# A change to a kernel

A Trainium2 kernel in Tile. Each change is traced through the code before it is run; then its result is given, and at the end why.

## The inputs

From the reference program:

~~~python
D_MODEL = 1024
BATCH = 1
SEQ = 1024
DEPTH = 1
DEC_BATCH = 1
DEC_SEQ = 32
PAST_LEN = 1024
CHUNK = 64
Q_BLOCK = 128
H_A = 8
D_NOPE = 64
D_ROPE = 32
D_VA = 64
D_CQ = 256
D_CKV = 256
ROPE_BASE = 10000.0
H_B = 4
D_HB = 64
W_B = H_B * 2 * D_HB
D_MIX = H_A * D_VA + W_B
D_IN = D_CQ + D_CKV + D_ROPE + 3 * W_B
D_FF = 2816
CONV_W = 3
D_PLE = 256
ALPHA = (2 * DEPTH) ** 0.25
BETA = (8 * DEPTH) ** -0.25
EPS = 1e-5
kernel_name = "hymba_mla_diffattn_convglu_stream_step"
_first_inputs = setup_inputs
_narrow_inputs = setup_inputs
~~~

The reference program's inputs, by name, type and shape:

~~~text
x_prompt: float32 [1, 1024, 1024]
x_sample: float32 [1, 32, 1024]
cache_ckv: float32 [1, 1, 1024, 256]
cache_krope: float32 [1, 1, 1024, 32]
cache_diff_k: float32 [1, 1, 1024, 4, 2, 64]
cache_diff_v: float32 [1, 1, 1024, 4, 128]
state_ffn_conv: float32 [1, 1, 2, 5632]
p_prompt: float32 [1, 1, 1024, 256]
p_sample: float32 [1, 1, 32, 256]
w_in: float32 [1, 1024, 2080]
g_cq: float32 [1, 256]
w_uq: float32 [1, 256, 768]
g_ckv: float32 [1, 256]
w_uk: float32 [1, 256, 512]
w_uv: float32 [1, 256, 512]
lambda_q1: float32 [1, 64]
lambda_k1: float32 [1, 64]
lambda_q2: float32 [1, 64]
lambda_k2: float32 [1, 64]
g_subln: float32 [1, 128]
w_o: float32 [1, 1024, 1024]
ln1_g: float32 [1, 1024]
ln1_b: float32 [1, 1024]
w_up: float32 [1, 1024, 5632]
conv_w: float32 [1, 3, 5632]
conv_b: float32 [1, 5632]
w_down: float32 [1, 2816, 1024]
ln2_g: float32 [1, 1024]
ln2_b: float32 [1, 1024]
w_ple_gate: float32 [1, 1024, 1024]
b_ple_gate: float32 [1, 1024]
w_ple_proj: float32 [1, 256, 1024]
~~~

## The kernel

This version passes the check below. Parts that the changes do not touch are left out, as marked.

~~~python
import math
from contextlib import ExitStack
import concourse.bass as bass
import concourse.tile as tile
from concourse import mybir
from concourse._compat import with_exitstack
F32 = mybir.dt.float32
F32R = mybir.dt.float32r
AF = mybir.ActivationFunctionType
ALU = mybir.AluOpType
AX = mybir.AxisListType
D = 1024
SEQ = 1024
DEC = 32
H_A = 8
H_B = 4
D_FF = 2816
NF = D_FF // 128
ALPHA = 2.0 ** 0.25
EPS = 1e-5
LAM_INIT = 0.8 - 0.6 * math.exp(-0.3 * 0)
SCALE_A = 96.0 ** -0.5
SCALE_B = 64.0 ** -0.5
BIG = 3.0e38
T = 1058
S0 = 1026
NB = ((0, 354), (354, 352), (706, 352))
TOK = [(t * 128, 128) for t in range(8)] + [(S0, DEC)]
@with_exitstack
def layer(ctx: ExitStack, tc: tile.TileContext, a, o):
    nc = tc.nc
    PE, ACT, DVE, POOL, SP = nc.tensor, nc.scalar, nc.vector, nc.gpsimd, nc.sync
    cpool = ctx.enter_context(tc.tile_pool(name="cpool", bufs=1))
    G = ctx.enter_context(tc.tile_pool(name="G", bufs=8))
    WP = ctx.enter_context(tc.tile_pool(name="WP", bufs=6))
    SL = ctx.enter_context(tc.tile_pool(name="SL", bufs=4))
    ST = ctx.enter_context(tc.tile_pool(name="ST", bufs=2))
    SM = ctx.enter_context(tc.tile_pool(name="SM", bufs=4))
    PM = ctx.enter_context(tc.tile_pool(name="PM", bufs=4, space=bass.MemoryType.PSUM))
    PD = ctx.enter_context(tc.tile_pool(name="PD", bufs=2, space=bass.MemoryType.PSUM))
    uid = [0]
    def nm(s):
        uid[0] += 1
        return f"{s}{uid[0]}"
    def gtile(shape, dt=F32R):
        return G.tile(shape, dt, tag="g", name=nm("g"))
    def pair(shape=(128, 2, T), dt=F32R):
        return WP.tile(list(shape), dt, tag="w", name=nm("w"))
    def slab(shape=(128, T), dt=F32):
        return SL.tile(list(shape), dt, tag="s", name=nm("s"))
    def stg(shape=(128, T)):
        return ST.tile(list(shape), F32, tag="t", name=nm("t"))
    def pm(shape=(128, 512)):
        return PM.tile(list(shape), F32, tag="m", name=nm("pm"))
    def pd(shape=(128, 1024)):
        return PD.tile(list(shape), F32, tag="d", name=nm("pd"))
    def small(n, dt=F32, tag=None, bufs=None):
        return SM.tile([128, n], dt, tag=tag or f"sm{n}", name=nm("sm"), bufs=bufs)
    def f(ap):
        return ap.bitcast(F32)
    def sub(eng, out, x, y):
        eng.tensor_tensor(out, x, y, ALU.subtract)
    def split(hi, lo, src, eng=None):
        ACT.copy(hi, src)
        sub(eng or DVE, lo, src, f(hi))
    gate = [None]
    def held(ins):
        if gate[0] is not None:
            tc.add_manual_dep(
                ins.ins,
                gate[0].ins.name,
                mybir.DependencyInfo(mybir.DependencyClass.NoSync, mybir.DependencyReason.DATA),
                reason="not ahead of its phase",
            )
        return ins
    def load(dst, src):
        return held(SP.dma_start(dst, src))
    def zero(ap):
        return held(POOL.memset(ap, 0.0))
    def scale(eng, out, x, s):
        return eng.tensor_scalar(out, x, s, 0.0, ALU.mult, ALU.add)
    def wload(srcs, n, eng=None):
        st = stg()
        for off, width, src in srcs:
            v = st[:, off : off + width]
            if len(src.shape) == 3:
                v = v.rearrange("p (a b) -> p a b", a=src.shape[1])
            load(v, src)
        w = pair()
        split(w[:, 0, :n], w[:, 1, :n], st[:, :n], eng)
        return w
    def three(ps, pairs):
        last = len(pairs) - 1
        for i, (sh, sl, mh, ml) in enumerate(pairs):
            PE.matmul(ps, sh, mh, start=(i == 0), stop=False)
            PE.matmul(ps, sh, ml, start=False, stop=False)
            PE.matmul(ps, sl, mh, start=False, stop=(i == last))
    def sample_rows(ps, st, wk, K, N):
        for k in range(K):
            hi, lo = wk(k)
            PE.matmul(ps[: 2 * DEC, :N], st(k), hi, start=(k == 0), stop=False)
            PE.matmul(ps[: 2 * DEC, :N], st(k), lo, start=False, stop=(k == K - 1))
    def compact(tiles, nk):
        d = small(512, F32R, tag="sam", bufs=1)[:, : nk * 64].rearrange("p (k h c) -> p k h c", k=nk, h=2)
        for i, g in enumerate(tiles):
            kk = min(2, nk - 2 * i)
            ACT.copy(d[:, 2 * i : 2 * i + kk], f(g[:, :kk, :, S0:T]))
        return d.rearrange("p k h c -> p k (h c)")
    def srow():
        return small(512, tag="srow", bufs=2)
    ident = cpool.tile([128, 128], F32, name="ident")
    SP.dma_start(ident, a["c_id"])
    neghalf = cpool.tile([128, 1], F32, name="neghalf")
    POOL.memset(neghalf, -0.5)
    def rstd(out, var, n, scale):
        v = small(n)
        w = v[: out.shape[0], :n]
        DVE.tensor_scalar(w, var, scale, EPS, ALU.mult, ALU.add)
        POOL.tensor_tensor(out, w, neghalf[: out.shape[0], 0:1].to_broadcast([out.shape[0], n]), ALU.pow)
# ... lines 120 to 123 left out
    def x_in(t):
        c0, n = TOK[t]
        st = stg()
        load(st[:n, :D], a["x_p"][c0 : c0 + n, :] if t < 8 else a["x_s"][:, :])
        for q in range(2):
            ps = pm((128, 4, 128))
            for j in range(4):
                k = 4 * q + j
                PE.transpose(ps[:, j, :n], st[:n, k * 128 : (k + 1) * 128], ident[:n, :n])
            for i in range(2):
                d = xT[2 * q + i]
                split(d[:, :, 0, c0 : c0 + n], d[:, :, 1, c0 : c0 + n], ps[:, 2 * i : 2 * i + 2, :n])
    def xs(k, hl, c0, n):
        return xT[k // 2][:, k % 2, hl, c0 : c0 + n]
    def feat_w(c):
        return wload([(0, 1024, w_in[:, :, c : c + 128])], 1024)
    def feat_block(w, dst, b):
        wv = w[:, :, :1024].rearrange("p h (k c) -> p h k c", k=8)
        c0, n = NB[b]
        ps = pm()
        three(ps[:, :n], [(wv[:, 0, k], wv[:, 1, k], xs(k, 0, c0, n), xs(k, 1, c0, n)) for k in range(8)])
        ACT.copy(dst[:, c0 : c0 + n], ps[:, :n])
# ... lines 146 to 174 left out
    def tok_tile(t, wk, N, out):
        c0, n = TOK[t]
        ps = pm()
        if t < 8:
            three(ps[:, :N], [(xs(k, 0, c0, n), xs(k, 1, c0, n), *wk(k)) for k in range(8)])
            out(ps[:, :N])
        else:
            sample_rows(ps, lambda k: xsam[:, k], wk, 8, N)
            s = srow()
            ACT.copy(s[:DEC, :N], ps[DEC : 2 * DEC, :N])
            DVE.tensor_tensor(s[:DEC, :N], ps[:DEC, :N], s[:DEC, :N], ALU.add)
            out(s[:DEC, :N])
    rows_s = cpool.tile([DEC, 1024], F32, name="rows_s", tag="x4")
# ... lines 188 to 198 left out
    def latent(t, which):
        def out_c(ps):
            n = ps.shape[0]
            junk = srow()
            ss = small(2)
            ACT.activation(junk[:n, :256], ps[:, :256], AF.Square, accum_out=ss[:n, 0:1])
            rstd(ss[:n, 1:2], ss[:n, 0:1], 1, 1.0 / 256.0)
            d = (cc[:, t] if t < 8 else cc_s)[:, which * 256 : (which + 1) * 256]
            DVE.scalar_tensor_tensor(d, ps[:, :256], ss[:n, 1:2], gbc[:n, which], ALU.mult, ALU.mult)
            if which:
                ACT.copy(kraw[:n, t], ps[:, 256:288])
                SP.dma_start(o["ckv_p"][t * 128 : (t + 1) * 128, :] if t < 8 else o["ckv_s"], d)
# ... lines 211 to 214 left out
    for t in range(9):
        tok_tile(t, lambda k: tuple(wc2[k // 3][:, hl, (k % 3) * 288 : (k % 3 + 1) * 288] for hl in (0, 1)), 288, latent(t, 1))
    kr = cpool.tile([128, 9, 32], F32, name="kr")
    x1, x2, co, si = kraw[:, :, :16], kraw[:, :, 16:], rt[:, :, :16], rt[:, :, 16:]
# ... lines 219 to 227 left out
    for t in range(9):
        tok_tile(t, lambda k: tuple(wc[k // 4][:, hl, (k % 4) * 256 : (k % 4 + 1) * 256] for hl in (0, 1)), 256, latent(t, 0))
    lam = cpool.tile([128, 1], F32, name="lam")
    lvs = stg()
# ... lines 232 to 234 left out
    ls = cpool.tile([128, 4], F32, name="ls")
# ... lines 236 to 239 left out
    DVE.tensor_tensor(lam, ls[:, 3:4], ls[:, 2:3], ALU.subtract)
    DVE.tensor_scalar(lam, lam, -LAM_INIT, None, ALU.add)
    g8 = cpool.tile([128, 128], F32, name="g8")
    load(g8, a["g_subln"].to_broadcast([128, 128]))
    scale(POOL, g8, g8, 1.0 - LAM_INIT)
    def dk_rows(t):
        c0, n = TOK[t]
        ps = pm((128, 4, 128))
        for h in range(4):
            PE.transpose(ps[:n, h], dk[:, h, c0 : c0 + n], ident)
        s = srow()
        ACT.copy(s[:n], ps[:n].rearrange("p h c -> p (h c)"))
        SP.dma_start(o["dk_p"][c0 : c0 + n, :] if t < 8 else o["dk_s"], s[:n])
    mixB = dq
    col = cpool.tile([128, 4], F32, name="col")
    load(col, a["c_col"])
    coef = cpool.tile([128, 1], F32, name="coef")
    DVE.tensor_scalar(coef, lam, col[:, 3:4], col[:, 2:3], ALU.mult, ALU.add)
    V = {}
    def sb_init():
        V["ds"] = slab()
        load(V["ds"][:, :1056], a["c_ds"])
        V["qbd"] = qbd = slab((128, 4, 2, 128), F32R)
        POOL.memset(f(qbd), 0.0)
        for h in range(4):
            for m in range(2):
                r = m * 64
                c = (h % 2) * 64 + m * 32
                split(qbd[r : r + 64, h, 0, c : c + 32], qbd[r : r + 64, h, 1, c : c + 32], dq[r : r + 64, h, S0:T])
        V["ptc"] = slab((128, 8, 128))
        V["ptl"] = cpool.tile([DEC, 128], F32, name="ptl", tag="ptl")
# ... lines 271 to 280 left out
            for j in range(4):
                PE.transpose(ps[:, j * 128 : (j + 1) * 128], st[:, j * 256 + i * 128 : j * 256 + (i + 1) * 128], ident)
            cs = slice(512 * q, 512 * q + 512)
            split(V["dkT"][i][:, 0, cs], V["dkT"][i][:, 1, cs], ps)
    def sb_scores(g):
        sb = slab()
        st = small(8, tag="bst", bufs=4)
        qbd, dkT = V["qbd"], V["dkT"]
        for b in range(3):
            c = slice(352 * b, 352 * b + 352)
            ps = pm()
            three(ps[:, :352], [(qbd[:, 2 * g + i, 0], qbd[:, 2 * g + i, 1], dkT[i][:, 0, c], dkT[i][:, 1, c]) for i in range(2)])
            DVE.scalar_tensor_tensor(sb[:, c], V["ds"][:, c], col[:, g : g + 1], ps[:, :352], ALU.mult, ALU.add)
        DVE.reduce_max(st[:, 0:1], sb[:, :1056], AX.X)
        DVE.tensor_scalar(st[:, 1:2], st[:, 0:1], -SCALE_B, None, ALU.mult)
        ACT.activation(sb[:, :1056], sb[:, :1056], AF.Exp, bias=st[:, 1:2], scale=SCALE_B, accum_out=st[:, 2:3])
        DVE.reciprocal(st[:, 3:4], st[:, 2:3])
        DVE.tensor_tensor(st[:, 4:5], st[:, 3:4], coef, ALU.mult)
        scale(POOL, sb[:, :1056], sb[:, :1056], st[:, 4:5])
        V["sb"] = sb
    def sb_turn(g):
        sb = V["sb"]
        for k in range(9):
            n = 128 if k < 8 else DEC
            pt = pm()
            PE.transpose(pt[:n, :128], sb[:, k * 128 : k * 128 + n], ident)
            v = pt[:n, :128].rearrange("p (h m q) -> p h m q", h=2, m=2)
            d = V["ptc"][:, k, g * 64 : (g + 1) * 64] if k < 8 else V["ptl"][:, g * 64 : (g + 1) * 64]
            d = d.rearrange("p (h q) -> p h q", h=2)
            ACT.copy(d, v[:, :, 0])
            DVE.tensor_tensor(d, v[:, :, 1], d, ALU.add)
    def sb_values(k0):
        if k0 == 0:
            V["po"] = pd()
        st = stg()
        load(st[:, :1024].rearrange("p (k c) -> p k c", k=2),
             a["cache_dv"].rearrange("(k p) c -> p k c", p=128)[:, k0 : k0 + 2])
        for j in range(2):
            PE.matmul(V["po"][:, :512], V["ptc"][:, k0 + j], st[:, j * 512 : (j + 1) * 512], start=(k0 + j == 0), stop=False)
    def sb_end():
        po = V["po"]
        PE.matmul(po[:, :512], V["ptl"], dv_s, start=False, stop=True)
        ob = srow()[:, :128]
        for h in range(4):
            ACT.copy(ob[h * 32 : (h + 1) * 32], po[h * 32 : (h + 1) * 32, h * 128 : (h + 1) * 128])
        junk = srow()[:, :128]
        ss = small(2)
        ACT.activation(junk, ob, AF.Square, accum_out=ss[:, 0:1])
        rstd(ss[:, 1:2], ss[:, 0:1], 1, 1.0 / 128.0)
        DVE.scalar_tensor_tensor(ob, ob, ss[:, 1:2], g8, ALU.mult, ALU.mult)
        pt = pm()
        PE.transpose(pt[:, :128], ob, ident)
        ACT.copy(mixB[:, :, S0:T], pt[:, :128].rearrange("p (h q) -> p h q", h=4))
    steps = [sb_init]
    for g in range(2):
        steps += [lambda g=g: sb_keys(g, 0), lambda g=g: sb_keys(g, 1), lambda g=g: sb_scores(g)]
        steps += [lambda t=t: dk_rows(t) for t in (range(0, 4) if g == 0 else range(4, 9))]
        steps += [lambda g=g: sb_turn(g)]
    steps += [lambda k=k: sb_values(k) for k in range(0, 8, 2)]
    dv = gtile([128, 8, 512], F32)
    for blk in range(2):
        wd = [wload([(0, 1024, w_in[:, 4 * i : 4 * i + 4, 1568 + 256 * blk : 1824 + 256 * blk])], 1024) for i in range(2)]
        for t in (8, 0, 1, 2, 3, 4, 5, 6, 7):
            def out_dv(ps, t=t):
                d = dv[:, t] if t < 8 else dv_s
                ACT.copy(d[:, 256 * blk : 256 * blk + 256], ps)
                if blk:
                    SP.dma_start(o["dv_p"][t * 128 : (t + 1) * 128, :] if t < 8 else o["dv_s"], d)
            tok_tile(t, lambda k: tuple(wd[k // 4][:, hl, (k % 4) * 256 : (k % 4 + 1) * 256] for hl in (0, 1)), 256, out_dv)
            if steps:
                steps.pop(0)()
            if blk and steps:
                steps.pop(0)()
    for s in steps:
        s()
    sb_end()
    def softmax_rows(ps, bias, n, sc, out, mx):
        DVE.tensor_tensor_reduce(out, ps, bias, -sc, BIG, ALU.add, ALU.min, mx)
    def chunks(n):
        r = [(c, min(512, n - c)) for c in range(0, n, 512)]
        return [(c, max(w, 256)) for c, w in r]
    bm, kq = {}, {}
    def prep_b(h):
        def bias():
            bm[h] = slab()
            if h == 0:
                load(bm[0][:, :1024], a["c_dist"])
            scale(POOL, bm[h][:, :1024], bm[max(h - 1, 0)][:, :1024], 0.25 if h else -2.0)
        def keys(m):
            r, q = m * 64, 64 - m * 64
            t4 = gtile([128, 4, T])
            K, Qh, Ql = t4[:, 0], t4[:, 1], t4[:, 2]
            ACT.copy(K[r : r + 64, :1024], dk[r : r + 64, h, :1024])
            scale(POOL, Qh[r : r + 64, :1024], dq[r : r + 64, h, :1024], 1.0)
            kq[h, m] = (K, Qh, Ql, t4)
        def low(m, c):
            r, q = m * 64, 64 - m * 64
            K, Qh, Ql, t4 = kq[h, m]
            cs = slice(c, c + 512)
            sub(DVE if h == 0 else POOL, Ql[r : r + 64, cs], dq[r : r + 64, h, cs], f(Qh[r : r + 64, cs]))
            sub(DVE if h == 0 else POOL, K[q : q + 64, cs], dk[r : r + 64, h, cs], f(K[r : r + 64, cs]))
            if c:
                SP.dma_start(f(t4[q : q + 64, 1:3, :1024]), f(t4[r : r + 64, 1:3, :1024]))
        return [lambda: (bias(), keys(0)), lambda: low(0, 0), lambda: low(0, 512), lambda: keys(1), lambda: low(1, 0), lambda: low(1, 512)]
    class UnitB:
        group = {}
        def __init__(self, h, i):
            self.h, self.i = h, i
        def front(self):
            h, i = self.h, self.i
            n = 128 * (i + 1)
            if i % 4 == 3:
                UnitB.group[h, i // 4] = small(16, tag="bss", bufs=3)
            ss = UnitB.group[h, i // 4]
            self.p = p2 = pair((128, 2, T), F32)
            st = small(8, tag="bst", bufs=4)
            for m in range(2):
                K, Qh, Ql, _ = kq[h, m]
                ps = pd()
                for c, w in chunks(n):
                    PE.matmul(ps[:, c : c + w], Qh[:, i * 128 : (i + 1) * 128], K[:, c : c + w], start=True, stop=False)
                    PE.matmul(ps[:, c : c + w], Ql[:, i * 128 : (i + 1) * 128], K[:, c : c + w], start=False, stop=True)
                softmax_rows(ps[:, :n], bm[h][:, 896 - 128 * i : 1024], n, SCALE_B, p2[:, m, :n], st[:, m : m + 1])
                acc = ss[:, i % 4 : i % 4 + 1] if m == 0 else st[:, 2:3]
                ACT.activation(p2[:, m, :n], p2[:, m, :n], AF.Exp, bias=st[:, m : m + 1], scale=-1.0, accum_out=acc)
            DVE.reciprocal(st[:, 3:4], st[:, 2:3])
            DVE.tensor_scalar(st[:, 4:5], ss[:, i % 4 : i % 4 + 1], st[:, 3:4], lam[:, 0:1], ALU.mult, ALU.mult)
            DVE.scalar_tensor_tensor(p2[:, 0, :n], p2[:, 1, :n], st[:, 4:5], p2[:, 0, :n], ALU.mult, ALU.add)
        def back(self):
            h, i, p2 = self.h, self.i, self.p
            ss = UnitB.group[h, i // 4]
            if i % 4 == 3:
                UnitB.po = pm((128, 4, 128))
            po = UnitB.po
            pT = slab((128, 8, 128))
            for k0 in range(0, i + 1, 4):
                kn = min(4, i + 1 - k0)
                pt = pm((128, 4, 128))
                for j in range(kn):
                    PE.transpose(pt[:, j], p2[:, 0, (k0 + j) * 128 : (k0 + j + 1) * 128], ident)
                ACT.copy(pT[:, k0 : k0 + kn], pt[:, :kn])
            ii = i % 4
            for k in range(i + 1):
                PE.matmul(po[:, ii], pT[:, k], dv[:, k, h * 128 : (h + 1) * 128], start=(k == 0), stop=(k == i))
            junk = srow()[:, :128]
            ACT.activation(junk, po[:, ii], AF.Square, accum_out=ss[:, 4 + ii : 5 + ii])
            if ii:
                return
            DVE.scalar_tensor_tensor(ss[:, 8:12], ss[:, 0:4], EPS, ss[:, 0:4], ALU.mult, ALU.mult)
            DVE.scalar_tensor_tensor(ss[:, 8:12], ss[:, 4:8], 1.0 / 128.0, ss[:, 8:12], ALU.mult, ALU.add)
            POOL.tensor_tensor(ss[:, 12:16], ss[:, 8:12], neghalf[:, 0:1].to_broadcast([128, 4]), ALU.pow)
            ob = srow()
            for q in range(4):
                DVE.scalar_tensor_tensor(ob[:, q * 128 : (q + 1) * 128], po[:, q], ss[:, 12 + q : 13 + q], g8, ALU.mult, ALU.mult)
            UnitB.out = (h, i // 4, ob)
        @staticmethod
        def finish():
            h, half, ob = UnitB.out
            UnitB.out = None
            pt = pm((128, 4, 128))
            for q in range(4):
                PE.transpose(pt[:, q], ob[:, q * 128 : (q + 1) * 128], ident)
            UnitB.last = ACT.copy(mixB[:, h, half * 512 : (half + 1) * 512], pt.rearrange("p a b -> p (a b)"))
    UnitB.out = None
    w_uq = a["w_uq"].rearrange("(k p) (h c) -> p k h c", p=128, c=96)
    w_uk = a["w_uk"].rearrange("(k p) c -> p k c", p=128)
    w_uv = a["w_uv"].rearrange("(k p) c -> p k c", p=128)
    SWAP = [(i + 16) % 32 for i in range(32)]
    L = {"vt": {}, "qrp": {}}
    def latent_in(t):
        if t == 0:
            L["cq"], L["ck"] = gtile([128, 2, 2, T]), gtile([128, 2, 2, T])
        c0, n = TOK[t]
        src = cc[:, t] if t < 8 else cc_s
        ps = pm((128, 4, 128))
        for j in range(4):
            PE.transpose(ps[:, j, :n], src[:, j * 128 : (j + 1) * 128], ident[:n, :n])
        for i, d in enumerate((L["cq"], L["ck"])):
            split(d[:, :, 0, c0 : c0 + n], d[:, :, 1, c0 : c0 + n], ps[:, 2 * i : 2 * i + 2, :n])
        if t == 8:
            for d in (L["cq"], L["ck"]):
                ACT.copy(d[:, :, :, 1024:S0], f(d[:, :, :, S0 : S0 + 2]))
    def weights_a(hf):
        h0 = 4 * hf
        L["wq"] = wload(
            [(256 * k, 256, w_uq[:, k, h0 : h0 + 4, 0:64]) for k in range(2)]
            + [(512 + 128 * k, 128, w_uq[:, k, h0 : h0 + 4, 64:96]) for k in range(2)],
            768,
        )
        L["wkv"] = wload(
            [(0, 512, w_uk[:, :, h0 * 64 : h0 * 64 + 256]), (512, 512, w_uv[:, :, h0 * 64 : h0 * 64 + 256])],
            1024,
        )
    def values(hf, t):
        if t == 0:
            L["vt"][hf] = gtile([128, 8, 4, 128])
        vt, wkv, ck = L["vt"][hf], L["wkv"], L["ck"]
        ps = pm()
        three(ps[:, :256], [(ck[:, k, 0, t * 128 : (t + 1) * 128], ck[:, k, 1, t * 128 : (t + 1) * 128],
                             wkv[:, 0, 512 + 256 * k : 768 + 256 * k], wkv[:, 1, 512 + 256 * k : 768 + 256 * k]) for k in range(2)])
        v = ps[:, :256].rearrange("p (h two c) -> p h two c", h=2, two=2)
        d = vt[:, t].rearrange("p (h two) c -> p h two c", two=2)
        for e in range(2):
            split(d[:, :, e, 64 * e : 64 * e + 64], d[:, :, e, 64 - 64 * e : 128 - 64 * e], v[:, :, e])
    def keys_init():
        L["QK"] = QK = [gtile([128, 2, 2, T]) for _ in range(2)]
        L["krs"] = krs = cpool.tile([128, DEC], F32R, name="krs")
        kps = pd()
        for t in range(8):
            PE.transpose(kps[:32, t * 128 : (t + 1) * 128], kr[:, t], ident)
        for e in range(2):
            split(QK[e][64:96, 1, 0, :1024], QK[e][64:96, 1, 1, :1024], kps[:32, :1024])
        kps = pm()
        PE.transpose(kps[:32, :DEC], kr[:DEC, 8], ident[:DEC, :DEC])
        ACT.copy(krs[0:32], kps[:32, :DEC])
        ACT.copy(krs[32:64], kps[:32, :DEC])
        sub(DVE, krs[64:96], kps[:32, :DEC], f(krs[0:32]))
        L["mixA"] = gtile([128, 4, T], F32)
        L["mask"] = slab()
        load(L["mask"][:, :1024], a["c_mask"])
        L["qsn"] = cpool.tile([128, 4, 64], F32, name="qs_nope", tag="y1")
        POOL.memset(L["qsn"], 0.0)
        L["qsr"] = cpool.tile([128, 2, 128], F32R, name="qs_rope", tag="y2")
    def rotary(hf):
        wq, cq = L["wq"], L["cq"]
        qrp = L["qrp"][hf] = pair()
        for c0, n in NB:
            tab = stg()
            load(tab[:, : 2 * n].rearrange("p (a c) -> p a c", a=2), a["c_rq"].rearrange("a p c -> p a c")[:, :, c0 : c0 + n])
            ps = pm()
            three(ps[:, :n], [(wq[:, 0, 512 + 128 * k : 640 + 128 * k], wq[:, 1, 512 + 128 * k : 640 + 128 * k],
                               cq[:, k, 0, c0 : c0 + n], cq[:, k, 1, c0 : c0 + n]) for k in range(2)])
            x, y = srow()[:, :n], srow()[:, :n]
            ACT.copy(y, ps[:, :n])
            DVE.tensor_tensor(x, ps[:, :n], tab[:, :n], ALU.mult)
            DVE.stream_shuffle(y, y, SWAP)
            POOL.tensor_tensor(y, y, tab[:, n : 2 * n], ALU.mult)
            DVE.tensor_tensor(x, x, y, ALU.add)
            split(qrp[:, 0, c0 : c0 + n], qrp[:, 1, c0 : c0 + n], x)
        for j in range(4):
            r = slice(32 * j, 32 * j + 32)
            for part, rows in ((0, 0), (1, 32), (0, 64)):
                ACT.copy(L["qsr"][rows : rows + 32, hf, 32 * j : 32 * j + 32], f(qrp[r, part, S0:T]))
    KB = ((0, 512), (512, 512))
    def prep_a(pr, park):
# ... lines 526 to 533 left out
        for which in range(2):
            cT = L["ck"] if which else L["cq"]
            ww = L["wkv"] if which else L["wq"]
            for c0, n in KB if which else NB:
                ps = pm()
                three(ps[:, :n], [(ww[:, 0, 256 * k + 128 * pp : 256 * k + 128 * pp + 128],
                                   ww[:, 1, 256 * k + 128 * pp : 256 * k + 128 * pp + 128],
                                   cT[:, k, 0, c0 : c0 + n], cT[:, k, 1, c0 : c0 + n]) for k in range(2)])
                cs = slice(c0, c0 + n)
                split(QK[0][0:64, which, 0, cs], QK[0][0:64, which, 1, cs], ps[0:64, :n])
                if park:
                    ACT.copy(L["park"][64 * which : 64 * which + 64, cs], ps[64:128, :n])
                else:
                    split(QK[1][0:64, which, 0, cs], QK[1][0:64, which, 1, cs], ps[64:128, :n])
                if c0 + n == T:
                    for e in range(2):
                        r = slice(64 * e, 64 * e + 64)
                        ACT.copy(L["qsn"][r, pr, 32 * e : 32 * e + 32], ps[r, S0 - c0 : T - c0])
    def unpark(pr):
        hf, j = pr // 2, 2 * (pr % 2) + 1
        d, src = L["QK"][1], L["park"]
        SP.dma_start(f(d[64:96, 0]), f(L["qrp"][hf][32 * j : 32 * j + 32]))
        for which in range(2):
            s = src[64 * which : 64 * which + 64, :1024]
            h, l = d[0:64, which, 0, :1024], d[0:64, which, 1, :1024]
            scale(POOL, h, s, 1.0)
            if which:
                DVE.tensor_tensor(l, s, f(h), ALU.subtract)
            else:
                sub(POOL, l, s, f(h))
    class UnitA:
        pts = {}
        def __init__(self, h, i):
            self.h, self.i = h, i
        def front(self):
            h, i = self.h, self.i
            n = 128 * (i + 1)
            qk = L["QK"][h % 2]
            Q, K = qk[:96, 0], qk[:96, 1]
            self.p = p = slab() if i % 3 else stg()
            st = small(4, tag="ast", bufs=4)
            ps = pd()
            for c, w in chunks(n):
                three(ps[:, c : c + w], [(Q[:, 0, i * 128 : (i + 1) * 128], Q[:, 1, i * 128 : (i + 1) * 128],
                                          K[:, 0, c : c + w], K[:, 1, c : c + w])])
            softmax_rows(ps[:, :n], L["mask"][:, 896 - 128 * i : 1024], n, SCALE_A, p[:, :n], st[:, 0:1])
            ACT.activation(p[:, :n], p[:, :n], AF.Exp, bias=st[:, 0:1], scale=-1.0, accum_out=st[:, 1:2])
            DVE.reciprocal(st[:, 2:3], st[:, 1:2])
            UnitA.last = scale(POOL, p[:, :n], p[:, :n], st[:, 2:3])
        def back(self):
            h, i, p = self.h, self.i, self.p
            vt = L["vt"][h // 4]
            j, ib = divmod(i, 2)
            kt = 2 * (j + 1)
            if ib:
                UnitA.pts = [pair((128, 2, 4, 256)) for _ in range((kt + 3) // 4)]
            pts = UnitA.pts
            if i in (7, 3):
                UnitA.po = pm()
            po = UnitA.po
            for k0 in range(0, i + 1, 4):
                kn = min(4, i + 1 - k0)
                pt = pm((128, 4, 128))
                for jj in range(kn):
                    PE.transpose(pt[:, jj], p[:, (k0 + jj) * 128 : (k0 + jj + 1) * 128], ident)
                d = pts[k0 // 4]
                split(d[:, 0, :kn, 128 * ib : 128 * ib + 128], d[:, 1, :kn, 128 * ib : 128 * ib + 128], pt[:, :kn])
            if ib:
                POOL.memset(f(pts[-1][:, :, (kt - 1) % 4, 0:128]), 0.0)
                return
            c = 256 * (j % 2)
            for k in range(kt):
                for hl in range(2):
                    PE.matmul(po[:, c : c + 256], vt[:, k, h % 4], pts[k // 4][:, hl, k % 4],
                              start=(k == 0 and hl == 0), stop=(k == kt - 1 and hl == 1))
            if j % 2 == 0:
                e = h % 2
                own, oth = slice(64 * e, 64 * e + 64), slice(64 - 64 * e, 128 - 64 * e)
                d = L["mixA"][own, h // 2, 256 * j : 256 * j + 512]
                ACT.copy(d, po[oth])
                DVE.tensor_tensor(d, po[own], d, ALU.add)
        finish = staticmethod(lambda: None)
    def sa_query():
        x = pair((128, 2, T), F32)
        L["wukT"] = wukT = x[:, 0, :1024].rearrange("p (a b) -> p a b", a=4)
        st = stg()
        load(st[:, :1024].rearrange("p (k c) -> p k c", k=2), w_uk)
        for k in range(2):
            ps = pm((128, 4, 128))
            for pr in range(4):
                PE.transpose(ps[:, pr], st[:, k * 512 + pr * 128 : k * 512 + pr * 128 + 128], ident)
            ACT.copy(wukT[:, :, k * 128 : (k + 1) * 128], ps)
        L["qab"] = qab = pair((128, 2, 2, 256))
        for k in range(2):
            ps = pm()
            for pr in range(4):
                PE.matmul(ps[:, pr * 64 : pr * 64 + 64], wukT[:, pr, k * 128 : (k + 1) * 128], L["qsn"][:, pr], start=True, stop=True)
            split(qab[:, k, 0], qab[:, k, 1], ps[:, :256])
    def sa_load():
        L["cth"] = gtile([128, 2, 2, T])
        g = gtile([128, 2, 2, T], F32)
        L["call"] = g[:, 0].rearrange("p a b -> p (a b)")[:, :2048].rearrange("p (k c) -> p k c", k=8)
        L["pta"] = g[:, 1].rearrange("p a b -> p (a b)")[:, :2048].rearrange("p (k c) -> p k c", k=8)
        load(L["call"], a["cache_ckv"].rearrange("(k p) c -> p k c", p=128))
    def sa_keys(k):
        cth, call = L["cth"], L["call"]
        for q in range(2):
            ps = pm()
            for j in range(4):
                PE.transpose(ps[:, j * 128 : (j + 1) * 128], call[:, 4 * q + j, k * 128 : (k + 1) * 128], ident)
            split(cth[:, k, 0, 512 * q : 512 * q + 512], cth[:, k, 1, 512 * q : 512 * q + 512], ps)
        ACT.copy(cth[:, k, :, 1024:1056], f(L["ck"][:, k, :, S0:T]))
    def sa_rotary():
        crs = stg()[:, :256].rearrange("p (k c) -> p k c", k=8)
        load(crs, a["cache_kr"].rearrange("(k p) c -> p k c", p=128))
        krc = L["krc"] = pair()[:, 0]
        kps = pd()
        for t in range(8):
            PE.transpose(kps[:32, t * 128 : (t + 1) * 128], crs[:, t], ident)
        ACT.copy(krc[0:32, :1024], kps[:32])
        ACT.copy(krc[32:64, :1024], kps[:32])
        sub(DVE, krc[64:96, :1024], kps[:32], f(krc[0:32, :1024]))
        ACT.copy(krc[:96, 1024:1056], f(L["krs"][:96]))
        L["ptal"] = cpool.tile([DEC, 256], F32, name="ptal", tag="ptl")
    def sa_scores(g):
        sb = L["sb", g] = slab()
        st = small(8, tag="bst", bufs=4)
        gs = slice(128 * g, 128 * g + 128)
        qab, cth, krc = L["qab"], L["cth"], L["krc"]
        for b in range(3):
            c = slice(352 * b, 352 * b + 352)
            ps = pm()
            PE.matmul(ps[:, :352], L["qsr"][:96, g], krc[:96, c], start=True, stop=False)
            for k in range(2):
                PE.matmul(ps[:, :352], qab[:, k, 0, gs], cth[:, k, 0, c], start=False, stop=False)
                PE.matmul(ps[:, :352], qab[:, k, 0, gs], cth[:, k, 1, c], start=False, stop=False)
                PE.matmul(ps[:, :352], qab[:, k, 1, gs], cth[:, k, 0, c], start=False, stop=(k == 1))
            ACT.copy(sb[:, c], ps[:, :352])
        DVE.reduce_max(st[:, 0:1], sb[:, :1056], AX.X)
        DVE.tensor_scalar(st[:, 1:2], st[:, 0:1], -SCALE_A, None, ALU.mult)
        ACT.activation(sb[:, :1056], sb[:, :1056], AF.Exp, bias=st[:, 1:2], scale=SCALE_A, accum_out=st[:, 2:3])
        DVE.reciprocal(st[:, 3:4], st[:, 2:3])
        scale(POOL, sb[:, :1056], sb[:, :1056], st[:, 3:4])
    def sa_turn(g):
        sb = L["sb", g]
        gs = slice(128 * g, 128 * g + 128)
        for k0 in range(0, 8, 4):
            pt = pm((128, 4, 128))
            for j in range(4):
                PE.transpose(pt[:, j], sb[:, (k0 + j) * 128 : (k0 + j + 1) * 128], ident)
            ACT.copy(L["pta"][:, k0 : k0 + 4, gs], pt)
        pt = pm()
        PE.transpose(pt[:DEC, :128], sb[:, 1024:1056], ident)
        ACT.copy(L["ptal"][:, gs], pt[:DEC, :128])
    def sa_values(k):
        if k == 0:
            L["ola"] = srow()
        ps = pm()
        for j in range(8):
            PE.matmul(ps[:, :256], L["call"][:, j, k * 128 : (k + 1) * 128], L["pta"][:, j], start=(j == 0), stop=False)
        PE.matmul(ps[:, :256], cc_s[:, 256 + k * 128 : 384 + k * 128], L["ptal"], start=False, stop=True)
        ACT.copy(L["ola"][:, k * 256 : (k + 1) * 256], ps[:, :256])
    def sa_end():
        wv = stg()
        load(wv[:, :1024].rearrange("p (k c) -> p k c", k=2), w_uv)
        ola = L["ola"]
        ps = pm()
        for pr in range(4):
            for k in range(2):
                PE.matmul(ps[:, pr * 64 : pr * 64 + 64], wv[:, k * 512 + pr * 128 : k * 512 + pr * 128 + 128],
                          ola[:, k * 256 + pr * 64 : k * 256 + pr * 64 + 64], start=(k == 0), stop=(k == 1))
        v = ps[:, :256].rearrange("p (pr e q) -> p pr e q", pr=4, e=2)
        for e in range(2):
            ACT.copy(L["mixA"][64 * e : 64 * e + 64, :, S0:T], v[64 * e : 64 * e + 64, :, e])
    units = [UnitB(h, i) for h in range(4) for i in range(7, -1, -1)]
    units += [UnitA(h, i) for h in range(8) for i in range(7, -1, -1)]
    hooks = {}
    def hook(n, *fs):
        hooks.setdefault(n, []).extend(fs)
    def open_gate():
        gate[0] = UnitB.last
    for h in range(3):
        for k, st in enumerate(prep_b(h + 1)):
            hook(8 * h + 1 + k, st)
    for t in range(9):
        hook(24 + t // 2, lambda t=t: latent_in(t))
    hook(24, open_gate, lambda: weights_a(0))
    hook(27, keys_init)
    hook(28, lambda: rotary(0))
    hook(30, lambda: prep_a(0, False))
    for t in range(8):
        hook(31, lambda t=t: values(0, t))
    for pr in range(1, 4):
        base = 32 + 16 * pr
        if pr == 2:
            hook(base - 14, lambda: weights_a(1))
            for t in range(8):
                hook(base - 12 + t // 2, lambda t=t: values(1, t))
            hook(base - 8, lambda: rotary(1))
        hook(base - 5, lambda pr=pr: prep_a(pr, True))
        hook(base + 3, lambda pr=pr: unpark(pr))
    for n, s in enumerate((sa_load, sa_query, lambda: sa_keys(0), lambda: sa_keys(1), sa_rotary, lambda: sa_scores(0),
                           lambda: sa_scores(1), lambda: sa_turn(0), lambda: sa_turn(1), lambda: sa_values(0), lambda: sa_values(1), sa_end)):
        hook(84 + n, s)
    for st in prep_b(0):
        st()
    LAG = 3
    for n in range(len(units) + LAG):
        for s in hooks.get(n, ()):
            s()
        if n < len(units):
            units[n].front()
        if n >= LAG:
            if UnitB.out:
                UnitB.finish()
            units[n - LAG].back()
    mixA = L["mixA"]
    gate[0] = UnitA.last
    acc = [gtile([128, 4, 1024], F32) for _ in range(2)]
    acc_s = cpool.tile([DEC, 1024], F32, name="acc_s", tag="x4")
    def arow(t):
        return acc[t // 4][:, t % 4] if t < 8 else acc_s
    hT = [gtile([128, 2, 2, T]) for _ in range(4)]
    order = (8, 7, 6, 5, 4, 3, 2, 1, 0)
    def mix_in(t):
        c0, n = TOK[t]
        for i in range(4):
            src = (mixA if i < 2 else mixB)[:, 2 * (i % 2) : 2 * (i % 2) + 2, c0 : c0 + n]
            split(hT[i][:, :, 0, c0 : c0 + n], hT[i][:, :, 1, c0 : c0 + n], src)
    mix_in(8)
    msam = compact(hT, 8)
    w_o = a["w_o"].rearrange("(k p) c -> p k c", p=128)
    lng = slab()
    lnb = slab()
    load(lng[:, :D], a["ln1_g"].to_broadcast([128, D]))
    load(lnb[:, :D], a["ln1_b"].to_broadcast([128, D]))
    def hs(k, hl, c0, n):
        return hT[k // 2][:, k % 2, hl, c0 : c0 + n]
    def proj_rows(t, wk, N, K=8, st=hs):
        c0, n = TOK[t]
        ps = pm()
        if t < 8:
            three(ps[:, :N], [(st(k, 0, c0, n), st(k, 1, c0, n), *wk(k)) for k in range(K)])
            return ps[:, :N], None
        sample_rows(ps, lambda k: msam[:, k], wk, K, N)
        return ps[:DEC, :N], ps[DEC : 2 * DEC, :N]
    def wo_block(c, N):
        return [wload([(0, 1024, w_o[:, i * (1024 // N) : (i + 1) * (1024 // N), c : c + N])], 1024) for i in range(8 * N // 1024)]
    def wo_at(ws, N):
        per = 1024 // N
        return lambda k: tuple(ws[k // per][:, hl, (k % per) * N : (k % per + 1) * N] for hl in (0, 1))
    def residual(t, c, N, ps, ps2, x):
        n = TOK[t][1]
        d = arow(t)[:n, c : c + N]
        DVE.scalar_tensor_tensor(d, x, ALPHA, ps, ALU.mult, ALU.add)
        if ps2 is not None:
            lo = small(512, tag="srow", bufs=2)
            ACT.copy(lo[:n, :N], ps2)
            DVE.tensor_tensor(d, d, lo[:n, :N], ALU.add)
    def xload(t, c, N):
        n = TOK[t][1]
        st = stg()
        load(st[:n, :N], a["x_p"][t * 128 : (t + 1) * 128, c : c + N] if t < 8 else a["x_s"][:, c : c + N])
        return st[:n, :N]
    def norm(r, n, g, b):
        bs = small(12, tag="bn")
        mv = small(4, tag="mv")
        for i in range(2):
            DVE.bn_stats(bs[:n, 6 * i : 6 * i + 6], r[:, 512 * i : 512 * i + 512])
        DVE.bn_aggr(mv[:n, 0:2], bs[:n].rearrange("p (a b) -> p a b", a=2))
        rstd(mv[:n, 2:3], mv[:n, 1:2], 1, 1.0)
        DVE.tensor_scalar(r, r, mv[:n, 0:1], mv[:n, 2:3], ALU.subtract, ALU.mult)
        POOL.tensor_tensor(r, r, g[:n, :D], ALU.mult)
        POOL.tensor_tensor(r, r, b[:n, :D], ALU.add)
    wb = [wo_block(256 * i, 256) for i in range(2)]
    mix_in(order[1])
    for i in range(2):
        wb.append(wo_block(256 * (i + 2), 256))
        for m, t in enumerate(order):
            x = xload(t, 256 * i, 256)
            if i == 0 and 1 < m + 1 < 9:
                mix_in(order[m + 1])
            ps, ps2 = proj_rows(t, wo_at(wb[i], 256), 256)
            residual(t, 256 * i, 256, ps, ps2, x)
    def h_rows(t):
        x = xload(t, 512, 512)
        for i in (2, 3):
            ps, ps2 = proj_rows(t, wo_at(wb[i], 256), 256)
            residual(t, 256 * i, 256, ps, ps2, x[:, 256 * (i - 2) : 256 * (i - 1)])
        norm(arow(t)[: TOK[t][1]], TOK[t][1], lng, lnb)
    def h_cols(t):
        c0, n = TOK[t]
        r = arow(t)[:n]
        ps = pd((128, 8, 128))
        for j in range(8):
            PE.transpose(ps[:, j, :n], r[:, j * 128 : (j + 1) * 128], ident[:n, :n])
        for i in range(4):
            d = hT[i]
            split(d[:, :, 0, c0 : c0 + n], d[:, :, 1, c0 : c0 + n], ps[:, 2 * i : 2 * i + 2, :n])
        scale(POOL, r, r, ALPHA)
    NM = 2 * NF
    cp = cpool.tile([128, 6, NM], F32, name="cp", tag="y1")
# ... lines 836 to 843 left out
    ucol = cpool.tile([128, 4, NM], F32, name="ucol", tag="y2")
    w_up = a["w_up"].rearrange("(k p) c -> p k c", p=128)
    w_dn = a["w_down"].rearrange("(k p) c -> p k c", p=128)
    def up_w(m):
        return wload([(0, 1024, w_up[:, :, m * 128 : (m + 1) * 128])], 1024)
    def up_block(w, U, b):
        wv_ = w[:, :, :1024].rearrange("p h (k c) -> p h k c", k=8)
        c0, n = NB[b]
        ps = pm()
        three(ps[:, :n], [(wv_[:, 0, k], wv_[:, 1, k], hs(k, 0, c0, n), hs(k, 1, c0, n)) for k in range(8)])
        ACT.copy(U[:, 2 + c0 : 2 + c0 + n], ps[:, :n])
    def up_slab():
        U = slab((128, T + 2))
        held(POOL.memset(U[:, 0:2], 0.0))
        return U
    def conv(m, U):
        ACT.copy(U[:, S0 : S0 + 2], cp[:, 4:6, m])
        POOL.tensor_copy(ucol[:, 0:2, m], U[:, 1024:1026])
        POOL.tensor_copy(ucol[:, 2:4, m], U[:, T : T + 2])
        z = slab()
        DVE.tensor_scalar(z, U[:, 0:T], cp[:, 0, m : m + 1], cp[:, 3, m : m + 1], ALU.mult, ALU.add)
        for j in (1, 2):
            DVE.scalar_tensor_tensor(z, U[:, j : j + T], cp[:, j, m : m + 1], z, ALU.mult, ALU.add)
        return z
    def up(m):
        w = up_w(m)
        U = up_slab()
        for b in (2, 1, 0):
            up_block(w, U, b)
        return conv(m, U)
    groups = [list(range(i, min(i + 4, NF))) for i in range(0, NF, 4)]
    acts = {}
    UnitF = [None]
    def glu(fi, zg=None):
        zg = up(fi) if zg is None else zg
        ACT.activation(zg, zg, AF.Gelu)
        zv = up(NF + fi)
        UnitF[0] = DVE.tensor_tensor(zg, zg, zv, ALU.mult)
        return zg
    def keep(fi, zg):
        if fi % 2 == 0:
            acts[fi // 2] = gtile([128, 2, 2, T])
        d = acts[fi // 2][:, fi % 2]
        split(d[:, 0], d[:, 1], zg)
    def down_rows(t, fs, ws, c, asam):
        c0, n = TOK[t]
        ps = pm()
        at = lambda i: acts[fs[i] // 2][:, fs[i] % 2]
        wk = lambda i: (ws[i][:, 0, c : c + 512], ws[i][:, 1, c : c + 512])
        if t < 8:
            three(ps, [(at(i)[:, 0, c0 : c0 + n], at(i)[:, 1, c0 : c0 + n], *wk(i)) for i in range(len(fs))])
        else:
            sample_rows(ps, lambda i: asam[:, i], wk, len(fs), 512)
        d = arow(t)[:n, c : c + 512]
        DVE.tensor_tensor(d, ps[:n], d, ALU.add)
        if t == 8:
            lo = small(512, tag="srow", bufs=2)
            ACT.copy(lo[:n], ps[n : 2 * n])
            DVE.tensor_tensor(d, d, lo[:n], ALU.add)
    def wdown(fs):
        return [wload([(0, 1024, w_dn[:, fi])], 1024) for fi in fs]
    NLAG = 2
    for m in range(9):
# ... lines 907 to 917 left out
    up_block(w0, U0, 0)
    gate[0] = None
    keep(0, glu(0, conv(0, U0)))
    for fi in groups[0][1:]:
        keep(fi, glu(fi))
    def down(fs, ws):
        asam = compact([acts[fi // 2] for fi in fs[::2]], len(fs))
        for t in order:
            for c in (0, 512):
                down_rows(t, fs, ws, c, asam)
    for gi, fs in enumerate(groups[:-2]):
        nxt = groups[gi + 1]
        ws = wdown(fs)
        z = glu(nxt[0])
        down(fs, ws)
        keep(nxt[0], z)
        for fi in nxt[1:]:
# ... lines 935 to 948 left out
    for j in range(4):
        PE.transpose(ps[:NM, j * 128 : (j + 1) * 128], ucol[:, j], ident)
    urow = small(512, tag="srow", bufs=2)
    ACT.copy(urow[:NM], ps[:NM])
    for j in range(4):
        d = o["conv_p"] if j < 2 else o["conv_s"]
        SP.dma_start(d[j % 2].rearrange("(m p) -> m p", p=128), urow[:NM, j * 128 : (j + 1) * 128])
    fs = groups[-1]
    ws = wdown(fs)
    asam = compact([acts[fi // 2] for fi in fs[::2]], len(fs))
    tabs = gtile([128, 4, T], F32)
    for i, key in enumerate(("ln2_g", "ln2_b", "b_gate")):
# ... lines 961 to 964 left out
    def p_in(t):
        c0, n = TOK[t]
        st = stg()
        load(st[:n, :256], a["p_p"][t * 128 : (t + 1) * 128, :] if t < 8 else a["p_s"])
        ps = pm((128, 4, 128))
        for k in range(2):
            PE.transpose(ps[:, k, :n], st[:n, k * 128 : (k + 1) * 128], ident[:n, :n])
        for k in range(2):
            split(pT[k][:, 0, c0 : c0 + n], pT[k][:, 1, c0 : c0 + n], ps[:, k, :n])
    h2 = {}
    def y_norm(t):
        for c in (0, 512):
            down_rows(t, fs, ws, c, asam)
        norm(arow(t)[: TOK[t][1]], TOK[t][1], tabs[:, 0], tabs[:, 1])
    def y_cols(t):
        n = TOK[t][1]
        r = arow(t)[:n]
        h2[t] = [slab((128, 8, 128), F32R) for _ in range(2)]
        ps = pd((128, 8, 128))
        for j in range(8):
            PE.transpose(ps[:, j, :n], r[:, j * 128 : (j + 1) * 128], ident[:n, :n])
        split(h2[t][0][:, :, :n], h2[t][1][:, :, :n], ps[:, :, :n])
# ... lines 987 to 1010 left out
_NAMES = {
# ... lines 1012 to 1024 left out
_OUTS = [
# ... lines 1026 to 1033 left out
def _constants():
    import numpy as np
    f32 = np.float32
    half = 16
    inv = (f32(1.0) / (f32(10000.0) ** (np.arange(half, dtype=f32) / f32(half)))).astype(f32)
    pos = np.arange(1056, dtype=f32)
    ang = (pos[:, None] * inv[None, :]).astype(f32)
    cos, sin = np.cos(ang).astype(f32), np.sin(ang).astype(f32)
    c = {"c_id": np.eye(128, dtype=f32)}
# ... lines 1043 to 1047 left out
    rq[0][:, :, :, cols] = cos.T
    rq[1][:, 0, :, cols] = -sin[:, None, :]
    rq[1][:, 1, :, cols] = sin[:, None, :]
    c["c_rq"] = rq.reshape(2, 128, T)
    p = np.arange(128)[:, None]
    s = np.arange(1024)[None, :] - 896
    barred = (s // 64) > (p // 64)
    c["c_dist"] = np.where(barred, f32(1e30), np.abs(p - s)).astype(f32)
    c["c_mask"] = np.where(barred, f32(-1e30), f32(0.0)).astype(f32)
    q = (np.arange(128) % 32)[:, None]
    c["c_ds"] = np.abs(1024 + q - np.arange(1056)[None, :]).astype(f32)
    r = np.arange(128)
    col = np.zeros((128, 4), f32)
# ... lines 1061 to 1066 left out
def kernel(**inputs):
# ... lines 1068 to 1076 left out
    for k, v in data.items():
        arrays[f"in_{k}"] = v
        a[k] = nc.dram_tensor(f"in_{k}", v.shape, _mybir.dt.from_np(v.dtype), kind="ExternalInput").ap()
    for k, s, _ in _OUTS:
        o[k] = nc.dram_tensor(f"out_{k}", s, F32, kind="ExternalOutput").ap()
# ... lines 1082 to 1086 left out
~~~

## The check

Each version is built for the chip and then run in the instruction-level simulator with its race detector on. The run must end, and the outputs must be finite and agree with the reference within bounds. A version can fail by a data race, a semaphore race, a deadlock, NaN or inf, wrong values, a read of memory that it has not written, or a refusal by the build. The simulator fills memory that was never written with NaN and refuses most reads of bytes that still belong to an earlier tile. Tile gives a tile its slot at its first write; tiles of one tag take their slots in the order in which the code first writes them, while other ready work may be reordered; a deadlock over slots is found when the kernel is built.

## Change 1, to the kernel above

~~~diff
--- before.py
+++ after.py
@@ -359,6 +359,9 @@
     def chunks(n):
         r = [(c, min(512, n - c)) for c in range(0, n, 512)]
         return [(c, max(w, 256)) for c, w in r]
+    hooks = {}
+    def hook(n, *fs):
+        hooks.setdefault(n, []).extend(fs)
     bm, kq = {}, {}
     def prep_b(h):
         def bias():
@@ -432,16 +435,13 @@
             ob = srow()
             for q in range(4):
                 DVE.scalar_tensor_tensor(ob[:, q * 128 : (q + 1) * 128], po[:, q], ss[:, 12 + q : 13 + q], g8, ALU.mult, ALU.mult)
-            UnitB.out = (h, i // 4, ob)
-        @staticmethod
-        def finish():
-            h, half, ob = UnitB.out
-            UnitB.out = None
+            hook(UnitB.step + 3, lambda: self.finish(ob))
+        def finish(self, ob):
+            h, half = self.h, self.i // 4
             pt = pm((128, 4, 128))
             for q in range(4):
                 PE.transpose(pt[:, q], ob[:, q * 128 : (q + 1) * 128], ident)
             UnitB.last = ACT.copy(mixB[:, h, half * 512 : (half + 1) * 512], pt.rearrange("p a b -> p (a b)"))
-    UnitB.out = None
     w_uq = a["w_uq"].rearrange("(k p) (h c) -> p k h c", p=128, c=96)
     w_uk = a["w_uk"].rearrange("(k p) c -> p k c", p=128)
     w_uv = a["w_uv"].rearrange("(k p) c -> p k c", p=128)
@@ -612,7 +612,6 @@
                 d = L["mixA"][own, h // 2, 256 * j : 256 * j + 512]
                 ACT.copy(d, po[oth])
                 DVE.tensor_tensor(d, po[own], d, ALU.add)
-        finish = staticmethod(lambda: None)
     def sa_query():
         x = pair((128, 2, T), F32)
         L["wukT"] = wukT = x[:, 0, :1024].rearrange("p (a b) -> p a b", a=4)
@@ -707,9 +706,6 @@
             ACT.copy(L["mixA"][64 * e : 64 * e + 64, :, S0:T], v[64 * e : 64 * e + 64, :, e])
     units = [UnitB(h, i) for h in range(4) for i in range(7, -1, -1)]
     units += [UnitA(h, i) for h in range(8) for i in range(7, -1, -1)]
-    hooks = {}
-    def hook(n, *fs):
-        hooks.setdefault(n, []).extend(fs)
     def open_gate():
         gate[0] = UnitB.last
     for h in range(3):
@@ -739,13 +735,12 @@
         st()
     LAG = 3
     for n in range(len(units) + LAG):
+        UnitB.step = n
         for s in hooks.get(n, ()):
             s()
         if n < len(units):
             units[n].front()
         if n >= LAG:
-            if UnitB.out:
-                UnitB.finish()
             units[n - LAG].back()
     mixA = L["mixA"]
     gate[0] = UnitA.last
~~~

### Trace

1. The diff, hunk by hunk.
 - Hunk 1 moves `hooks` and `hook` ahead of `prep_b`. No buffer is touched.
 - Hunk 2: `UnitB.back` no longer stores `UnitB.out`. It registers `hook(UnitB.step + 3, lambda: self.finish(ob))`. `finish` becomes a method using `self.h` and `self.i // 4`. It touches `ob` (tag "srow", 2 slots), `pt` (tag "m", 4 slots) and `mixB`.
 - Hunk 3 removes `UnitA.finish`.
 - Hunk 4 removes the old place of `hooks`.
 - Hunk 5 sets `UnitB.step = n` and drops the per-step `if UnitB.out: UnitB.finish()`.

2. Python names. `UnitB.step` is set at the head of each trip, before any `back`. `hook` is defined before it is called. `self` and `ob` in the lambda are locals of that one `back` call, so neither is rebound later. The key `step + 3` always exceeds the current n, so no list grows while it is being walked and no entry is missed. The unit index is `8h + (7 - i)`, so i=4 and i=0 give indices 3, 7, 11, ..., 27, 31. Their backs run at n = 6, 10, 14, 18, 22, 26, 30, 34. The finishes therefore run at n = 9, 13, 17, 21, 25, 29, 33, 37; before, they ran at 7, 11, ..., 27, 31, 35. The loop reaches 98, so every finish is issued. Head and half come out as before: `self.i // 4` is 1 for i=4 and 0 for i=0.

3. Who reads `UnitB.last`? `open_gate` at hook 24 does. By then the finishes at 9, 13, 17 and 21 have set it, so the attribute exists. It names the copy of h=2, half 1 (back at 18). Before, it named the one from the back at 22, finished at 23. The gate is an older ACT copy that is traced earlier, so this edge closes no cycle.

4. `mixB = dq`: does the later write to `mixB[:, h, ...]` meet a read of `dq`? The `dq[..., h, ...]` reads of columns below 1024 sit in `prep_b(h)`, traced before the units of head h. For h=3 they are at hooks 17 to 22, and the first h=3 write is at 33. The readers of `mixB`, in `mix_in`, come after the loop. Program order is preserved in both directions and Tile tracks these accesses; no stale value here.

5. Lifetime of `ob` against the `junk` tiles, first trips. Tag "srow" has 2 slots. At n=6, `junk` is written by ACT, then `ob` by DVE. `ob` now lives until the transposes of n=9. In between, `back` at n=7 and n=8 each writes one `junk`, which nothing reads. Does the second one need the slot of `ob`? Slots come from a free pool: `ob` holds one, the junk of n=7 frees the other once written, and the junk of n=8 takes that. At n=9 the finish is traced before the next `back`. With only junks in the window, one free slot suffices. A middle trip, n=18 to 21, has the hooks of `prep_b(3)`, which use slabs and gtiles but no `srow`. Closed for those windows.

6. Which other `srow` users fall into a window? The windows are 6–9, 10–13, 14–17, 18–21, 22–25, 26–29, 30–33 and 34–37. `rotary` has `x, y = srow()[:, :n], srow()[:, :n]`. It is hooked by `hook(28, lambda: rotary(0))` and, for pr=2, at base-8 = 64-8 = 56. The second lies outside every window. The first lies inside 26–29: `ob` of h=2, i=0 (index 23) is made at n=26, and its finish is now in hook 29. Before, that finish ran at n=27, ahead of `rotary(0)`.

7. `rotary(0)` by hand, block (0, 354):
 - `ACT.copy(y, ps[:, :n])` is the first write of y. `ob` holds slot A; the junk of n=27 has come and gone in slot B; y takes B.
 - `DVE.tensor_tensor(x, ps[:, :n], tab[:, :n], ALU.mult)` is the first write of x. A belongs to `ob` and B to y, so none is free.
 - y is released only after `DVE.tensor_tensor(x, x, y, ALU.add)`, which needs x.
 - `ob` is released only after `PE.transpose(pt[:, q], ob[...], ident)` of the finish at n=29.
 So x of block 0 waits for that finish.

8. Can the scheduler bring the finish forward? Its transposes write a fresh `pt = pm(...)`, tag "m", 4 slots, and tiles of one tag are first written in code order. Ahead of it stand the three `ps = pm()` of `rotary(0)` and the two `pt` tiles of `back` at n=28 (unit 25, i=6: k0 = 0 and 4). The slots of "m" then are:
 - `UnitB.po`, taken in `back` of unit 24 (i=7) at n=27. It is read until unit 27's back at n=30, so it holds one.
 - `ps` of block 0, still to be read by the blocked x multiply: two.
 - `ps` of block 1 (354, 352). Its matmuls can run, but its reader `ACT.copy(y, ...)` needs an "srow" slot and comes after x in that tag's order: three.
 - `ps` of block 2 (706, 352), likewise unread: four.
 The `pt` of `back` at n=28 finds no slot, and the finish's `pt` is behind it.

9. Does anything break the ring? `po` cannot be freed early, since units 25, 26 and 27 still write columns of it and their transposes need "m" slots behind the blocked ones. The `ps` tiles of `rotary` need x. x needs `ob` freed. `ob` needs the finish's transposes. Those need an "m" slot. Using other ready work first does not help, because both tags keep their first-write order. If blocks 1 and 2 have not taken their slots yet, they still precede the finish's `pt` in that order, so the state is reached on any schedule.

10. Remaining places. `latent_in(8)` at hook 28 stands before `rotary(0)` and its `ps` is read by splits, so it drains. `keys_init` at 27 uses `pd` and one `pm`, both drained. `srow` is also used by `sa_values` from hook 93 on, far past 37, with no `ob` alive. Windows 30–33 and 34–37 hold `prep_a` and `values`, whose printed lines take no `srow`; part of `prep_a` is left out and the verdict does not rest on it. No operand changes engine or memory, and no tile grows.

11. Weighing. Names, gate, `mixB` order and the junk windows are sound. The one fault is the longer life of `ob` across `rotary(0)`, which needs both "srow" slots. It closes a ring through "srow" and "m" that does not depend on timing, and the build should find it while allocating slots, before any simulation. The forecast is a deadlock over slots at build time.

Verdict before the run: it deadlocks (chance of passing: 4 in 100).

### Result

The version deadlocked.

~~~text
DeadlockException: Deadlock detected!
Tile t534_3609 (needed by I-3610, InstDMACopy from kernel.py::77) is waiting for a slot of tag 't' of pool 'ST' (bufs=2); all of that tag's slots are held by t526_3573, t530_3591.
Tile sm528_3582 (needed by I-3585, InstTensorTensor from kernel.py::515) is waiting for a slot of tag 'srow' of pool 'SM' (bufs=2); all of that tag's slots are held by sm506_3468, sm529_3583.
Tile pm544_3656 (needed by I-3657, InstMatmult from kernel.py::423) is waiting for a slot of tag 'm' of pool 'PM' (bufs=4); all of that tag's slots are held by pm519_3537, pm527_3575, pm531_3593, pm535_3611.
Tile pd550_3684 (needed by I-3685, InstMatmult from kernel.py::404) is waiting for a slot of tag 'd' of pool 'PD' (bufs=2); all of that tag's slots are held by pd541_3642, pd542_3647.
If the tiles on a line above must be live at the same time, raise bufs= for their tag or give some of them another tag.
  line 1077, in kernel: with _tile.TileContext(nc, schedule_with_timeline_sim=True) as tc:
~~~

## Trying a fix

Steps 7 and 8 found this: sm528 is x of block 0, held off by sm506 (`ob`) and sm529 (y), while pm519 is `UnitB.po` and pm527, pm531, pm535 are the rotary `ps`. `rotary(0)` must follow the n=29 finish; hook 30 keeps the delay of three.

~~~diff
--- before.py
+++ after.py
@@ -716,5 +716,5 @@
     hook(24, open_gate, lambda: weights_a(0))
     hook(27, keys_init)
-    hook(28, lambda: rotary(0))
+    hook(30, lambda: rotary(0))
     hook(30, lambda: prep_a(0, False))
     for t in range(8):
~~~

At hook 30 the finish of n=29 is already traced and the next `ob` comes only in the later `back`, so x and y get both "srow" slots. `prep_a(0)` is registered after it and still finds `qrp`. In tag "w", `qrp` meets two weight pairs and three `p2`, six in all. Later windows meet no printed `srow` pair. The left-out lines of `prep_a` are the remaining risk, a small one. Chance of passing: 88 in 100.

The patched version passed the check.

The run confirms that the patch cures the ring while the finish keeps its delay of three; it was not run on a chip. It puts `rotary(0)` in code order behind the fronts of units 28 and 29 and the backs of units 25 and 26. "six in all" counts only up to the hook: the front of unit 30 follows in the same step and asks for a seventh "w" tile, which has to wait for the `p2` that the back of unit 27 reads. "`rotary(0)` must follow the n=29 finish" is too strong: the message also offers more `bufs` or another tag, so `ob` is another place to mend. "still finds `qrp`" rests on left-out lines of `prep_a`.

## Why change 1 failed

Tiles of one tag are first written in code order, as the check states, so a reader that needs a slot queued behind a blocked tile cannot free what that tile waits for. Before the change, `finish` ran at n=27, and its `pt` stood ahead of the `pm` tiles of `rotary(0)` at hook 28. The transposes could therefore release `ob` before x and y needed both slots.

On a chip. The build stops while the instructions are being ordered, so no program exists and nothing reaches a chip.

The trace in hindsight. The forecast was right, and steps 7 to 9 decided it. The result settles step 9's doubt about blocks 1 and 2, since their `ps` did take slots. Step 3 is false in "h=2, half 1 (back at 18)": the back at 18 is unit 15, h=1, i=0, half 0. Step 10 is false in "Windows 30–33 and 34–37 hold `prep_a` and `values`": `prep_a(0)` is at hook 30, before the `ob` of that step is made, and the eight `values(0, t)` are at hook 31. The next `prep_a` is at 43, so 34–37 holds neither. Neither error touches the ring.

To carry over. When a change delays the last read of a pool tile, list all the code traced in the added steps, hooks and the loop's own calls alike, and count the slots it needs of that tag at once, then check whether the delayed reader itself needs a slot queued behind that code.
